# A change to a kernel

A Trainium2 kernel in Tile. Each change is traced through the code before it is run; then its result is given, and at the end why.

## The inputs

From the reference program:

~~~python
D_MODEL = 2048
BATCH = 1
SEQ = 256
DEPTH = 1
DEC_BATCH = 8
DEC_SEQ = 1
PAST_LEN = 2048
PAGE_SIZE = 128
N_MLSTM_HEADS = 4
MLSTM_DK = D_MODEL // 8
MLSTM_DV = D_MODEL // 4
MLSTM_QK = N_MLSTM_HEADS * MLSTM_DK
MLSTM_V = N_MLSTM_HEADS * MLSTM_DV
MLSTM_CHUNK = 64
HEAD_DIM = 64
N_Q_HEADS = D_MODEL // HEAD_DIM
N_KV_HEADS = 4
GROUP = N_Q_HEADS // N_KV_HEADS
ATT_Q = N_Q_HEADS * HEAD_DIM
ATT_KV = N_KV_HEADS * HEAD_DIM
WINDOW = 128
ROT_DIM = HEAD_DIM // 4
ROPE_THETA = 500000.0
D_FF = 11 * D_MODEL // 4
CONV_WIDTH = 3
EPS = 1e-6
D_IN = 2 * MLSTM_QK + 2 * MLSTM_V + 2 * N_MLSTM_HEADS + ATT_Q + 2 * ATT_KV + 2 * D_MODEL
kernel_name = "hybrid_mlstm_swa_sink_convffn_step"
_drawn_inputs = setup_inputs
def setup_inputs(seed: int = 0) -> dict:
    key = jax.random.key(seed)
    ks = jax.random.split(key, 24)
    f32 = jnp.float32
    L = DEPTH
    def nrm(k, shape, s):
        return jax.random.normal(k, shape, f32) * s
    return {
        "x_prompt": nrm(ks[0], (BATCH, SEQ, D_MODEL), 1.0),
        "x_sample": nrm(ks[1], (DEC_BATCH, DEC_SEQ, D_MODEL), 1.0),
        "state_mlstm_c": nrm(ks[2], (L, DEC_BATCH, N_MLSTM_HEADS, MLSTM_DV, MLSTM_DK), 0.1),
        "state_mlstm_n": nrm(ks[3], (L, DEC_BATCH, N_MLSTM_HEADS, MLSTM_DK), 0.1),
        "state_mlstm_m": nrm(ks[4], (L, DEC_BATCH, N_MLSTM_HEADS), 0.5),
        "cache_swa_k": nrm(ks[5], (L, DEC_BATCH, WINDOW, N_KV_HEADS, HEAD_DIM), 1.0),
        "cache_swa_v": nrm(ks[6], (L, DEC_BATCH, WINDOW, N_KV_HEADS, HEAD_DIM), 1.0),
        "state_ffn_conv": nrm(ks[7], (L, DEC_BATCH, CONV_WIDTH - 1, 2 * D_FF), 1.0),
        "g_pre_mix": 1.0 + nrm(ks[8], (L, D_MODEL), 0.05),
        "w_in": nrm(ks[9], (L, D_MODEL, D_IN), D_MODEL ** -0.5),
        "b_if": jnp.concatenate([-1.0 + nrm(ks[10], (L, N_MLSTM_HEADS), 0.1),
                                 3.0 + nrm(ks[11], (L, N_MLSTM_HEADS), 0.1)], axis=-1),
        "attn_sinks": nrm(ks[12], (L, N_Q_HEADS), 0.5),
        "w_branch_a": nrm(ks[13], (L, MLSTM_V, D_MODEL), MLSTM_V ** -0.5),
        "w_branch_b": nrm(ks[14], (L, ATT_Q, D_MODEL), ATT_Q ** -0.5),
        "w_out": nrm(ks[15], (L, D_MODEL, D_MODEL), D_MODEL ** -0.5),
        "g_post_mix": 1.0 + nrm(ks[16], (L, D_MODEL), 0.05),
        "g_pre_ffn": 1.0 + nrm(ks[17], (L, D_MODEL), 0.05),
        "w_up": nrm(ks[18], (L, D_MODEL, 2 * D_FF), D_MODEL ** -0.5),
        "w_conv": nrm(ks[19], (L, CONV_WIDTH, 2 * D_FF), CONV_WIDTH ** -0.5),
        "b_conv": nrm(ks[20], (L, 2 * D_FF), 0.02),
        "w_down": nrm(ks[21], (L, D_FF, D_MODEL), D_FF ** -0.5),
        "g_post_ffn": 1.0 + nrm(ks[22], (L, D_MODEL), 0.05),
    }
def setup_inputs(seed=0):
    import zlib
    import numpy as np
    out = dict(_drawn_inputs(seed))
    spreads = {}
    factors = {'attn_sinks': 4.85, 'b_conv': 3.44}
    for name, (base, spread) in spreads.items():
        noise = np.random.default_rng([zlib.crc32(name.encode()), seed]).standard_normal(out[name].shape)
        drawn = base * np.exp(spread * noise) if base else spread * noise
        out[name] = __import__('jax').numpy.asarray(drawn.astype(out[name].dtype))
    for name, factor in factors.items():
        out[name] = (out[name] * factor).astype(out[name].dtype)
    return out
~~~

## The kernel

This version passes the check below. Parts that the changes do not touch are left out, as marked.

~~~python
from contextlib import ExitStack
import numpy as np
import concourse.bacc as bacc
import concourse.bass as bass
import concourse.tile as tile
from concourse import mybir
from concourse.bass_utils import run_bass_kernel_spmd
F32 = mybir.dt.float32
F32R = mybir.dt.float32r
AF = mybir.ActivationFunctionType
ALU = mybir.AluOpType
AX = mybir.AxisListType
NOSYNC = mybir.DependencyInfo(mybir.DependencyClass.NoSync, mybir.DependencyReason.DATA)
PSUM = bass.MemoryType.PSUM
D = 2048
TP = 256
NB = 8
NT = TP + NB
KT = D // 128
DFF = 5632
FT = DFF // 128
EPS = 1e-6
PAST = 2048
NEG = -1.0e30
C_COS, C_SIN, C_MASK, C_UO, C_MGT, C_NEG3, C_SNK, C_SNKS, C_LEN = 0, 264, 528, 912, 1168, 1296, 1680, 1712, 1714
F_W, F_PAST, F_LEN = 0, 88 * 4, 88 * 4 + 88 * 16
def build(tc, a, o):
    nc = tc.nc
    V, S, G, T = nc.vector, nc.scalar, nc.gpsimd, nc.tensor
    with ExitStack() as ctx:
        wp = ctx.enter_context(tc.tile_pool(name="wp", bufs=3))
        up = ctx.enter_context(tc.tile_pool(name="up", bufs=28))
        cp = ctx.enter_context(tc.tile_pool(name="cp", bufs=6))
        kp = ctx.enter_context(tc.tile_pool(name="kp", bufs=1))
        tp = ctx.enter_context(tc.tile_pool(name="tp", bufs=2))
        pa = ctx.enter_context(tc.tile_pool(name="pa", bufs=4, space=PSUM))
        pm = ctx.enter_context(tc.tile_pool(name="pm", bufs=4, space=PSUM))
        dr = ctx.enter_context(tc.tile_pool(name="dr", bufs=1, space=bass.MemoryType.DRAM))
        def u(dt=F32, shape=(128, 4, NT), nm="u"):
            return up.tile(list(shape), dt, tag="u", name=nm)
        def cslot(shape, nm="cs"):
            return cp.tile(list(shape), F32, tag="c", name=nm)
        def bank(nm="m"):
            return pm.tile([128, 512], F32, tag="m", name=nm)
        def tmp(nm, shape=(128, NT), bufs=2, tag=None, dt=F32):
            return tp.tile(list(shape), dt, tag=tag or nm, name=nm, bufs=bufs)
        running, waiting = [], []
        clock = [0, 0]
        latest = [None, None]
        def paced(ins, engine):
            tc.add_manual_dep(ins.ins, latest[engine].ins.name, NOSYNC, reason="paced")
        def step():
            clock[0] += 1
            if waiting and clock[0] >= clock[1]:
                gen, gap = waiting.pop(0)
                clock[1] = clock[0] + gap
                running.append(gen)
            for gen in list(running):
                if next(gen, 1):
                    running.remove(gen)
        def launch(gen, gap=0):
            waiting.append((gen, gap))
        def drain():
            while running or waiting:
                clock[1] = 0
                step()
        def product(src, n, xh, xl, K, cuts=None, ahead=None):
            ps = [pa.tile([128, 512], F32, tag="a", name="acc") for _ in range(n)]
            if cuts is None:
                cuts = list(range(0, K, 8 // n)) + [K]
            for k0, k1 in zip(cuts, cuts[1:]):
                kn = k1 - k0
                if ahead:
                    ahead(k0, k1)
                with tc.high_priority(0 if ahead else 4000):
                    raw = wp.tile([128, 8, 128], F32, tag="raw", name="raw")
                    wh = wp.tile([128, 8, 128], F32R, tag="wh", name="wh")
                    wl = wp.tile([128, 8, 128], F32R, tag="wl", name="wl")
                    m = n * kn
                    nc.sync.dma_start(out=raw[:, :m, :].rearrange("p (n k) c -> p n k c", n=n),
                                      in_=src[:, :, k0:k0 + kn, :].rearrange("n p k c -> p n k c"))
                    latest[0] = S.copy(out=wh[:, :m, :], in_=raw[:, :m, :])
                    latest[1] = V.tensor_sub(out=wl[:, :m, :], in0=raw[:, :m, :], in1=wh[:, :m, :].bitcast(F32))
                for i in range(n):
                    for k in range(kn):
                        kt, w = k0 + k, i * kn + k
                        h, l = xh[kt // 4][:, kt % 4, :], xl[kt // 4][:, kt % 4, :]
                        T.matmul(ps[i][:, :NT], wh[:, w, :], h, start=kt == 0, stop=False)
                        T.matmul(ps[i][:, :NT], wh[:, w, :], l, start=False, stop=False)
                        T.matmul(ps[i][:, :NT], wl[:, w, :], h, start=False, stop=kt == K - 1)
                if kn == 8:
                    step()
            return [p[:, :NT] for p in ps]
        def one(src, j, xh, xl, K=KT):
            return product(src[j:j + 1], 1, xh, xl, K)[0]
        def split(hi, lo, src):
            S.copy(out=hi, in_=src)
            V.tensor_sub(out=lo, in0=src, in1=hi.bitcast(F32))
        xh, xl = [u(F32R, nm="xh") for _ in range(4)], [u(F32R, nm="xl") for _ in range(4)]
        xr = [u(nm="xr") for _ in range(4)]
        gv = kp.tile([128, 4, 16], F32, name="gv")
        WT = a["w_in"]
        T_QM, T_KM, T_VM, T_OM, T_QA, T_KA, T_GA, T_GB = 0, 8, 16, 32, 48, 64, 68, 84
        onec = kp.tile([128, 1], F32, name="onec")
        V.memset(onec, 1.0)
        epsc = kp.tile([128, 1], F32, name="epsc")
        V.memset(epsc, EPS)
        warm = tmp("warm", (128, NT), tag="t3", dt=F32R)
        V.memset(warm.bitcast(F32), 0.0)
        S.activation(out=tmp("w1", (128, 1)), in_=onec, func=AF.Sqrt)
        wb = bank("warm")
        for i in range(18):
            T.matmul(wb[:, :NT], warm[:, 0:128], warm, start=i == 0, stop=i == 17)
        def squares(ps, sq, k, n):
            for t, t0 in enumerate((0, 128, NT - 128)):
                T.matmul(ps[:, t:t + 1], sq[:, t0:t0 + 128], onec, start=k == 0 and t == 0, stop=k == n - 1 and t == 2,
                         skip_group_check=True)
        pend = []
        xacc = u(shape=(128, 2, NT), nm="xacc")
        def flush_squares():
            for k0, k1 in pend:
                xc = xr[k0 // 4][:, k0 % 4:k0 % 4 + k1 - k0, :]
                if k1 <= 2:
                    S.activation(out=xacc[:, k0:k1, :], in_=xc, func=AF.Square)
                else:
                    sq = u(shape=(128, 2, NT), nm="sq")
                    S.activation(out=sq, in_=xc, func=AF.Square)
                    V.tensor_add(out=xacc, in0=xacc, in1=sq)
            pend.clear()
        def load_x(k0, k1):
            nc.sync.dma_start(out=xr[k0 // 4][:, k0 % 4:k0 % 4 + k1 - k0, :], in_=a["x"][:, k0:k1, :])
            if k0 == 0:
                nc.sync.dma_start(out=gv, in_=a["g"])
            for k in range(k0, k1):
                xk, gk = xr[k // 4][:, k % 4, :], gv[:, 0, k:k + 1]
                hi, lo = xh[k // 4][:, k % 4, :], xl[k // 4][:, k % 4, :]
                S.activation(out=hi, in_=xk, func=AF.Copy, scale=gk)
                V.scalar_tensor_tensor(out=lo, in0=xk, scalar=gk, in1=hi.bitcast(F32),
                                       op0=ALU.mult, op1=ALU.subtract)
            flush_squares()
            pend.append((k0, k1))
        psk = product(WT[T_KA:T_KA + 4], 4, xh, xl, KT, [0, 1, 2, 4, 6, 8, 10, 12, 14, 16], load_x)
        flush_squares()
        kc = kp.tile([128, 256], F32, name="kc")
        ident, ones = kc[:, 0:128], kc[:, 128:256]
        kt_ = kp.tile([128, C_LEN], F32, tag="kbig", name="katt")
        bif = kp.tile([4, 2], F32, name="bif")
        ms = kp.tile([8, 4], F32, name="ms")
        d8 = kp.tile([8, 8], F32, name="d8")
# ... lines 150 to 156 left out
        UO = kt_[:, C_UO:C_UO + 256]
        snk, snks = kt_[:, C_SNK:C_SNK + 32], kt_[:, C_SNKS:C_SNKS + 1]
        kr_ = kp.tile([128, 768], F32R, tag="sA", name="kr_")
        Mgt_r, NEG_r, id_r, ones_r = kr_[:, 0:128], kr_[:, 128:512], kr_[:, 512:640], kr_[:, 640:768]
        V.tensor_copy(out=kr_[:, 0:512], in_=kt_[:, C_MGT:C_MGT + 512])
        V.tensor_copy(out=kr_[:, 512:768], in_=kc)
        def rstd_from(sqs, nm, ahead=5000):
            with tc.high_priority(ahead):
                ps = bank("rs")
                for i, sq in enumerate(sqs):
                    squares(ps, sq, i, len(sqs))
                q = tmp("rq", (128, 16), tag="rq")
                v, r, w = q[:, 0:3], q[:, 3:6], q[:, 6:9]
                S.activation(out=r, in_=ps[:, 0:3], func=AF.Sqrt, scale=1.0 / D, bias=epsc)
                V.tensor_scalar(out=v, in0=ps[:, 0:3], scalar1=1.0 / D, scalar2=EPS, op0=ALU.mult, op1=ALU.add)
                V.reciprocal(out=r, in_=r)
                V.tensor_mul(out=w, in0=r, in1=r)
                V.scalar_tensor_tensor(out=w, in0=w, scalar=-0.5, in1=v, op0=ALU.mult, op1=ALU.mult)
                V.scalar_tensor_tensor(out=r, in0=w, scalar=1.5, in1=r, op0=ALU.add, op1=ALU.mult)
                pb = bank("rb")[:, :NT]
                for t, (c0, c1, i0) in enumerate(((0, 128, 0), (128, 256, 0), (256, NT, 120))):
                    T.matmul(pb[:, c0:c1], r[:, t:t + 1].to_broadcast([128, 128]), ident[:, i0:i0 + c1 - c0],
                             start=True, stop=True)
                if not nm:
                    return pb
                sb = kp.tile([128, NT], F32, tag="rstd", name=nm)
                S.copy(out=sb, in_=pb)
                return sb
        def load_sqrt(src):
            S.activation(out=tmp("w1", (128, 1)), in_=src, func=AF.Sqrt)
        rstd = rstd_from([xacc[:, 0, :], xacc[:, 1, :]], "rstd")
        rot = list(range(8, 16)) + list(range(0, 8)) + list(range(16, 32))
        V.tensor_mul(out=cosT, in0=cosT, in1=rstd)
        V.tensor_mul(out=sinT, in0=sinT, in1=rstd)
        def rope(dst, src):
            kr, sh = tmp("kr", tag="t1"), tmp("sh", tag="t2")
            V.stream_shuffle(out=sh, in_=src, mask=rot)
            V.tensor_mul(out=kr, in0=src, in1=cosT)
            G.tensor_mul(out=sh, in0=sh, in1=sinT)
            G.tensor_add(out=dst, in0=kr, in1=sh)
        KZh, KZl = ([u(F32R, (128, 2, 2, 256), nm) for _ in range(2)] for nm in ("KZh", "KZl"))
        VHL = u(F32R, (128, 2, 4, 128), "VHL")
        kraw, kro = u(nm="kraw"), u(nm="kro")
        kvs = kp.tile([128, 4, NB], F32, name="kvs")
        for f in range(4):
            S.copy(out=kraw[:, f, :], in_=psk[f])
        for f in range(2):
            G.memset(KZh[f].bitcast(F32), 0.0)
            G.memset(KZl[f].bitcast(F32), 0.0)
        for f in range(2):
            rope(kro[:, f, :], kraw[:, f, :])
            for h in range(2):
                src = kro[64 * h:64 * h + 64, f, 0:TP]
                for par in range(2):
                    S.copy(out=KZh[f][64 * par:64 * par + 64, h, par, :], in_=src)
                for par in range(2):
                    V.tensor_sub(out=KZl[f][64 * par:64 * par + 64, h, par, :], in0=src,
                                 in1=KZh[f][64 * h:64 * h + 64, h, h, :].bitcast(F32))
        G.dma_start(out=o["k_new"], in_=kro[:, 0:2, 128:NT])
        for f in range(2):
            V.tensor_mul(out=kro[:, 2 + f, :], in0=kraw[:, 2 + f, :], in1=rstd)
            b = bank("vt")
            for t in range(2):
                T.transpose(b[:, 128 * t:128 * t + 128], kro[:, 2 + f, 128 * t:128 * t + 128], ident)
# ... lines 221 to 223 left out
        G.dma_start(out=o["v_new"], in_=kro[:, 2:4, 128:NT])
        V.tensor_copy(out=kvs, in_=kro[:, :, TP:NT])
# ... lines 226 to 384 left out
        ps = pa.tile([128, 512], F32, tag="a", name="acc")[:, :NT]
        for k0 in (0, 8):
            with tc.high_priority(4000):
                raw = wp.tile([128, 8, 128], F32, tag="raw", name="raw")
                wg = wp.tile([128, 8, 128], F32R, tag="wh", name="wh")
# ... lines 390 to 397 left out
        R_I, R_LF = gr[0:4, 0, :], gr[0:4, 1, :]
        t0, t1, t2, t3 = (gt[0:4, i, :] for i in range(4))
        rows = kp.tile([128, 4, 256], F32R, tag="sB", name="rows")
        G.memset(rows.bitcast(F32), 0.0)
        S.copy(out=t1, in_=ps[64:68, :])
        S.copy(out=t2, in_=ps[96:100, :])
        V.tensor_add(out=R_I, in0=ps[0:4, :], in1=t1)
        V.tensor_mul(out=R_I, in0=R_I, in1=rstd[0:4, :])
        V.tensor_scalar(out=R_I, in0=R_I, scalar1=bif[:, 0:1], scalar2=None, op0=ALU.add)
        V.tensor_add(out=t0, in0=ps[32:36, :], in1=t2)
        V.tensor_mul(out=t0, in0=t0, in1=rstd[0:4, :])
        gc = kp.tile([128, 4, 4], F32, name="gc")
        gch = kp.tile([128, 2, 4], F32R, name="gch")
        gcl = kp.tile([128, 2, 4], F32, name="gcl")
        sel = kp.tile([128, 4, 128], F32R, tag="sC", name="sel")
        for h in range(4):
            V.tensor_copy(out=sel[:, h, :], in_=ident[:, h:h + 1].to_broadcast([128, 128]))
        wd = kp.tile([128, 2, 4, 8], F32, name="wd")
        st = kp.tile([8, 4, 4], F32, name="st")
        mnew, wi, dc, em = (st[:, i, :] for i in range(4))
        def gates():
# ... lines 419 to 426 left out
            V.tensor_sub(out=t1, in0=t1, in1=t3)
            V.scalar_tensor_tensor(out=R_LF, in0=t0, scalar=0.0, in1=t1, op0=ALU.min, op1=ALU.add)
            yield
            V.tensor_tensor_scan(out=t0[:, 0:TP], data0=R_LF[:, 0:TP], data1=R_I[:, 0:TP], initial=0.0,
                                 op0=ALU.add, op1=ALU.max)
            G.dma_start(out=o["m_p"], in_=t0[:, TP - 1:TP])
            S.activation(out=t1[:, 0:TP], in_=t0[:, 0:TP], func=AF.Exp, scale=-1.0)
            V.tensor_scalar(out=t0[:, 0:TP], in0=t0[:, 0:TP], scalar1=-1.0, scalar2=None, op0=ALU.mult)
            split(rows[0:4, 0, :], rows[0:4, 1, :], t0[:, 0:TP])
            split(rows[0:4, 2, :], rows[0:4, 3, :], t1[:, 0:TP])
            yield
            yield
            yield
            b = bank("gt")
            for q, row in enumerate((R_I, R_LF)):
                for blk in range(2):
                    T.transpose(b[:, 8 * q + 4 * blk:8 * q + 4 * blk + 4], row[:, 128 * blk:128 * blk + 128], ident[0:4, 0:4])
                T.transpose(b[0:8, 16 + 4 * q:20 + 4 * q], row[:, TP:NT], ident[0:4, 0:4])
            gs = kp.tile([8, 2, 4], F32, name="gs")
# ... lines 446 to 448 left out
            lfm = kp.tile([8, 4], F32, name="lfm")
# ... lines 450 to 453 left out
            V.tensor_sub(out=dc, in0=lfm, in1=mnew)
            V.tensor_scalar(out=em, in0=mnew, scalar1=-1.0, scalar2=None, op0=ALU.mult)
            S.activation(out=st[:, 1:4, :], in_=st[:, 1:4, :], func=AF.Exp)
            dx = kp.tile([8, 2, 4, 8], F32, name="dx")
            for q, row in enumerate((wi, dc)):
                V.tensor_mul(out=dx[:, q], in0=row.unsqueeze(2).to_broadcast([8, 4, 8]),
                             in1=d8.unsqueeze(1).to_broadcast([8, 4, 8]))
            yield
            yield
            yield
            b = bank("gb8")
            T.matmul(b[:, 0:64], ones[0:8, :], dx.rearrange("p q h b -> p (q h b)"), start=True, stop=True)
            V.tensor_copy(out=wd, in_=b[:, 0:64].rearrange("p (q h b) -> p q h b", q=2, h=4))
        running.append(gates())
        Bp = []
        for c in range(4):
            t = u(nm="Bp")
            for i in range(4):
                ps = one(WT, T_GB + 4 * c + i, xh, xl)
                V.tensor_mul(out=t[:, i, :], in0=ps, in1=rstd)
            Bp.append(t)
        kqd = dr.tile([4, NB, 512], F32, name="kqd")
        ns = up.tile([8, 4, 256], F32, tag="u", name="ns")
        G.dma_start(out=ns, in_=a["n"])
        hmh, hml, wvs = [], [], []
        hS = kp.tile([128, 16, NB], F32, name="hS")
        oS = kp.tile([128, 16, NB], F32, name="oS")
        rds = kp.tile([128, 4, NB], F32, name="rds")
        wv = kp.tile([128, 16, NB], F32, name="wv")
        def qk_products(hd):
            qk = u(nm="qk")
            for i in range(2):
                ps = one(WT, T_QM + 2 * hd + i, xh, xl)
                V.tensor_mul(out=qk[:, i, :], in0=ps, in1=rstd)
            for i in range(2):
                ps = one(WT, T_KM + 2 * hd + i, xh, xl)
                V.scalar_tensor_tensor(out=qk[:, 2 + i, :], in0=ps, scalar=0.0625, in1=rstd,
                                       op0=ALU.mult, op1=ALU.mult)
            return qk
        def decay(hd, qk, box):
            b = bank("kq8")
            for i in range(4):
                T.transpose(b[0:8, 128 * i:128 * i + 128], qk[:, i, TP:NT], ident)
# ... lines 497 to 499 left out
            G.dma_start(out=kqd[hd], in_=kq8)
            b = bank("ktk")
            for t in range(2):
                for i in range(2):
                    T.transpose(b[:, 256 * t + 128 * i:256 * t + 128 * i + 128],
                                qk[:, 2 + i, 128 * t:128 * t + 128], ident)
            ktk = u(shape=(128, 2, 256), nm="ktk")
            S.copy(out=ktk, in_=b.rearrange("p (t d) -> p t d", t=2))
            wk = u(F32R, (128, 1024), nm="wk")
            Bh, Bl = wk[:, 0:384], wk[:, 384:768]
            for dst, src in ((Bh, gch.bitcast(F32)), (Bl, gcl)):
                V.tensor_scalar(out=dst[:, 0:256], in0=UO, scalar1=src[:, 0, hd:hd + 1], scalar2=None, op0=ALU.mult)
                V.tensor_scalar(out=dst[:, 256:384], in0=UO[:, 0:128], scalar1=src[:, 1, hd:hd + 1], scalar2=None,
                                op0=ALU.mult)
            yield
            yield
            Gb, Sb = bank("G"), bank("S")
            T.matmul(Gb[:, 0:384], Mgt_r, Bh, start=True, stop=False)
            T.matmul(Gb[:, 0:384], Mgt_r, Bl, start=False, stop=False)
            T.matmul(Gb[:, 0:384], id_r, NEG_r, start=False, stop=False)
            T.matmul(Gb[:, 128:256], ones_r, Bh[:, 256:384], start=False, stop=False)
            T.matmul(Gb[:, 128:256], ones_r, Bl[:, 256:384], start=False, stop=False)
            for x in range(2):
                T.matmul(Gb[:, 0:256], sel[:, hd, :], rows[:, x, :], start=False, stop=False)
            for x in range(2):
                T.matmul(Gb[:, 256:384], sel[:, hd, :], rows[:, x, 128:256], start=False, stop=x == 1)
            for i in range(2):
                T.matmul(Sb[:, 0:256], qk[:, 2 + i, 0:128], qk[:, i, 0:256], start=i == 0, stop=i == 1)
            for i in range(2):
                T.matmul(Sb[:, 256:384], qk[:, 2 + i, 128:256], qk[:, i, 128:256], start=i == 0, stop=i == 1)
            W = u(shape=(128, 1024), nm="W")
# ... lines 531 to 537 left out
            for t, (c0, wc) in enumerate(((256, 255), (640, 383))):
                hi, lo, wc = Rh[:, c0:c0 + 256], Rl[:, c0:c0 + 256], W[:, wc:wc + 1]
                S.activation(out=hi, in_=ktk[:, t, :], func=AF.Copy, scale=wc)
                V.scalar_tensor_tensor(out=lo, in0=ktk[:, t, :], scalar=wc, in1=hi.bitcast(F32),
                                       op0=ALU.mult, op1=ALU.subtract)
            nh = ns[:, hd, :]
            dn = tmp("dn", (8, 12))
            den, dd = dn[:, 0:1], dn[:, 4:12]
            V.tensor_scalar(out=nh, in0=nh, scalar1=dc[:, hd:hd + 1], scalar2=None, op0=ALU.mult)
            V.scalar_tensor_tensor(out=nh, in0=kq8[:, 256:512], scalar=wi[:, hd:hd + 1], in1=nh,
                                   op0=ALU.mult, op1=ALU.add)
            V.tensor_tensor_reduce(out=nj, in0=nh, in1=kq8[:, 0:256], scale=1.0, scalar=0.0, op0=ALU.mult,
                                   op1=ALU.add, accum_out=den)
            S.activation(out=den, in_=den, func=AF.Abs)
            V.tensor_max(out=den, in0=den, in1=em[:, hd:hd + 1])
            V.reciprocal(out=den, in_=den)
            V.tensor_scalar(out=dd, in0=d8, scalar1=den, scalar2=None, op0=ALU.mult)
            yield
            yield
            Db, nb = bank("den"), bank("n")
            for x, r in enumerate((Rh, Rl)):
                T.matmul(Db[:, 0:256], ones_r, r[:, 0:256], start=x == 0, stop=False)
                T.matmul(Db[:, 128:256], ones_r, r[:, 512:640], start=False, stop=x == 1)
            for x in range(2):
                T.matmul(Db[:, 256:512], sel[:, hd, :], rows[:, 2 + x, :], start=x == 0, stop=x == 1)
            for x, r in enumerate((Rh, Rl)):
                for c0 in (256, 640):
                    T.matmul(nb[:, 0:256], ones_r, r[:, c0:c0 + 256], start=x == 0 and c0 == 256,
                             stop=x == 1 and c0 == 640)
            T.matmul(nb[:, 256:264], ones[0:8, :], dd, start=True, stop=True)
            V.tensor_copy(out=rds[:, hd, :], in_=nb[:, 256:264])
# ... lines 569 to 573 left out
            V.reciprocal(out=rden, in_=rden)
            box += [Rh, Rl, rden]
        def memory(hd, vT, box):
            vh, vl = u(F32R, (128, 2, 512), "vh"), u(F32R, (128, 2, 512), "vl")
            for t in range(2):
                b = bank("vtk")
                for i in range(4):
                    T.transpose(b[:, 128 * i:128 * i + 128], vT[:, i, 128 * t:128 * t + 128], ident)
                split(vh[:, t, :], vl[:, t, :], b)
            V.tensor_mul(out=wv[:, 4 * hd:4 * hd + 4, :], in0=vT[:, :, TP:NT],
                         in1=wd[:, 0, hd, :].unsqueeze(1).to_broadcast([128, 4, 8]))
            wvs.append(hd)
            yield
            while len(box) < 3:
                yield
            Rh, Rl, rden = box[:3]
            h, cf = u(shape=(128, 4, 256), nm="h"), u(shape=(128, 4, 256), nm="cf")
            yield
            for j in range(4):
                b = bank("nc")
                dv = slice(128 * j, 128 * j + 128)
                for x, (vv, r) in enumerate(((vh, Rh), (vh, Rl), (vl, Rh))):
                    T.matmul(b, vv[:, 0, dv], r[:, 0:512], start=x == 0, stop=False)
                    T.matmul(b[:, 128:512], vv[:, 1, dv], r[:, 512:896], start=False, stop=x == 2)
                V.tensor_mul(out=h[:, j, :], in0=b[:, 0:256], in1=rden)
                S.copy(out=cf[:, j, :], in_=b[:, 256:512])
                yield
            G.dma_start(out=o["c_p"][hd], in_=cf)
            while len(box) < 4:
                yield
            so = box[3]
            V.tensor_mul(out=h, in0=h, in1=so[:, :, 0:TP])
            split(hmh[hd][:, :, 0:TP], hml[hd][:, :, 0:TP], h)
        nums = [kp.tile([128, 4, NB], F32, name=f"num{h}") for h in range(2)]
        def load_state(i):
            hd, bi = divmod(i, NB)
            if bi % 2 == 0:
                kb = cslot((128, 2, 512), "kb")
                G.dma_start(out=kb, in_=kqd[hd, bi:bi + 2, :].partition_broadcast(128))
                kbs.append(kb)
            Ct = cslot((128, 4, 256), "Ct")
            G.dma_start(out=Ct, in_=a["c"][hd, bi])
            cts.append(Ct)
        kbs, cts = [], []
        def states():
            for i in range(4 * NB):
                hd, bi = divmod(i, NB)
                num = nums[hd % 2]
                while len(wvs) <= hd:
                    yield
                if i == 0:
                    load_state(0)
                    for _ in range(3):
                        yield
                if i + 1 < 4 * NB:
                    while len(wvs) <= (i + 1) // NB:
                        yield
                    load_state(i + 1)
                kb, Ct = kbs[i // 2][:, bi % 2, :], cts[i]
                paced(S.activation(out=Ct, in_=Ct, func=AF.Copy, scale=wd[:, 1, hd, bi:bi + 1]), 0)
                for j in range(4):
                    V.scalar_tensor_tensor(out=Ct[:, j, :], in0=kb[:, 256:512], scalar=wv[:, 4 * hd + j, bi:bi + 1],
                                           in1=Ct[:, j, :], op0=ALU.mult, op1=ALU.add)
                    cj = tmp("cj", (128, 256), tag="t2")
                    V.tensor_tensor_reduce(out=cj, in0=Ct[:, j, :], in1=kb[:, 0:256], scale=1.0, scalar=0.0,
                                           op0=ALU.mult, op1=ALU.add, accum_out=num[:, j, bi:bi + 1])
                G.dma_start(out=o["c_s"][hd, bi], in_=Ct)
                if bi == NB - 1:
                    V.tensor_mul(out=hS[:, 4 * hd:4 * hd + 4, :], in0=num,
                                 in1=rds[:, hd, :].unsqueeze(1).to_broadcast([128, 4, 8]))
                for _ in range(3):
                    yield
            V.tensor_mul(out=hS, in0=hS, in1=oS)
            for hd in range(4):
                split(hmh[hd][:, :, TP:NT], hml[hd][:, :, TP:NT], hS[:, 4 * hd:4 * hd + 4, :])
        qk = qk_products(0)
        drain()
        for c in range(4):
            paced(S.activation(out=Bp[c], in_=Bp[c], func=AF.Sigmoid), 0)
        boxes = [[] for _ in range(4)]
        running.append(decay(0, qk, boxes[0]))
        for j in range(16):
            ps = one(a["wb"], j, hah, hal)
            V.tensor_mul(out=Bp[j // 4][:, j % 4, :], in0=ps, in1=Bp[j // 4][:, j % 4, :])
        running.append(states())
        for hd in range(4):
            if hd:
                qk = qk_products(hd)
                running.append(decay(hd, qk, boxes[hd]))
            vT = u(nm="vT")
            for i in range(4):
                ps = one(WT, T_VM + 4 * hd + i, xh, xl)
                V.tensor_mul(out=vT[:, i, :], in0=ps, in1=rstd)
            hmh.append(u(F32R, nm="hmh"))
            hml.append(u(F32R, nm="hml"))
            running.append(memory(hd, vT, boxes[hd]))
            so = u(nm="so")
            for i in range(4):
                ps = one(WT, T_OM + 4 * hd + i, xh, xl)
                V.tensor_mul(out=so[:, i, :], in0=ps, in1=rstd)
            S.activation(out=so, in_=so, func=AF.Sigmoid)
            V.tensor_copy(out=oS[:, 4 * hd:4 * hd + 4, :], in_=so[:, :, TP:NT])
            boxes[hd].append(so)
        ga = []
        for c in range(4):
            t = u(nm="ga")
            for i in range(4):
                ps = one(WT, T_GA + 4 * c + i, xh, xl)
                V.tensor_mul(out=t[:, i, :], in0=ps, in1=rstd)
            S.activation(out=t, in_=t, func=AF.Sigmoid)
            ga.append(t)
        drain()
        G.dma_start(out=o["n_s"], in_=ns)
        xs = []
        for c in range(4):
            t = cslot((128, 4, NT), "xs")
            G.dma_start(out=t, in_=a["x"][:, 4 * c:4 * c + 4, :])
            xs.append(t)
        fk = kp.tile([128, F_LEN], F32, tag="kbig", name="fk")
        G.dma_start(out=fk, in_=a["fk"])
        cw = fk[:, 0:352].rearrange("p (f w) -> p f w", w=4)
        past = fk[:, F_PAST:F_LEN].rearrange("p (f b w) -> p f b w", b=NB, w=2)
        pc = kp.tile([128, 88, NB], F32, tag="sA", name="pc")
        up_p = kp.tile([128, 88, 2], F32, tag="sC", name="up_p")
        pc2 = u(shape=(128, 88, NB), nm="pc2")
        G.tensor_mul(out=pc, in0=past[:, :, :, 0], in1=cw[:, :, 0:1].to_broadcast([128, 88, NB]))
        G.tensor_mul(out=pc2, in0=past[:, :, :, 1], in1=cw[:, :, 1:2].to_broadcast([128, 88, NB]))
        G.tensor_add(out=pc, in0=pc, in1=pc2)
        G.tensor_copy(out=past[:, :, :, 0], in_=past[:, :, :, 1])
        mxh, mxl = [], []
        for c in range(4):
            hi, lo = u(F32R, nm="mxh"), u(F32R, nm="mxl")
            for i in range(4):
                ps = one(a["wa"], 4 * c + i, hmh, hml)
                V.tensor_mul(out=ga[c][:, i, :], in0=ps, in1=ga[c][:, i, :])
                V.tensor_add(out=ga[c][:, i, :], in0=ga[c][:, i, :], in1=Bp[c][:, i, :])
                split(hi[:, i, :], lo[:, i, :], ga[c][:, i, :])
            mxh.append(hi)
            mxl.append(lo)
        def normed(w, K, xh, xl, gi, nm):
            acc = tmp("nacc", bufs=1)
            outs, last = [], []
            for j in range(16):
                if j % 4 == 0:
                    t = u(nm=nm)
                    outs.append(t)
                ps = one(w, j, xh, xl, K)
                sq = acc if j == 0 else tmp("nsq", tag="t2", bufs=2)
                with tc.high_priority(5000 if j == 15 else 0):
                    S.activation(out=sq, in_=ps, func=AF.Square)
                if j == 12:
                    load_sqrt(sq[:, 0:1])
                S.activation(out=t[:, j % 4, :], in_=ps, func=AF.Copy, scale=gv[:, gi, j:j + 1])
                if j >= 14:
                    last.append(sq)
                elif j:
                    G.tensor_add(out=acc, in0=acc, in1=sq)
            return outs, rstd_from([acc] + last, None)
        mog, r1 = normed(a["wo"], KT, mxh, mxl, 1, "mog")
        h2h, h2l = [u(F32R, nm="h2h") for _ in range(4)], [u(F32R, nm="h2l") for _ in range(4)]
        acc2 = u(shape=(128, 2, NT), nm="acc2")
        sq2 = [u(shape=(128, 4, NT), nm="sq2") for _ in range(3)]
        r1b = r1.unsqueeze(1).to_broadcast([128, 2, NT])
        with tc.high_priority(5000):
            for k0, k1 in ((0, 1), (1, 2), (2, 4), (4, 6), (6, 8), (8, 10), (10, 12), (12, 14), (14, 16)):
                m, x2 = (t[k0 // 4][:, k0 % 4:k0 % 4 + k1 - k0, :] for t in (mog, xs))
                V.tensor_mul(out=m, in0=m, in1=r1b[:, 0:k1 - k0, :])
                (V if k1 <= 4 else G).tensor_add(out=x2, in0=x2, in1=m)
                for k in range(k0, k1):
                    gk = gv[:, 2, k:k + 1]
                    xk, hi, lo = (t[k // 4][:, k % 4, :] for t in (xs, h2h, h2l))
                    S.activation(out=hi, in_=xk, func=AF.Copy, scale=gk)
                    V.scalar_tensor_tensor(out=lo, in0=xk, scalar=gk, in1=hi.bitcast(F32),
                                           op0=ALU.mult, op1=ALU.subtract)
        for c in range(8):
            x2 = xs[c // 2][:, 2 * (c % 2):2 * (c % 2) + 2, :]
            if c == 0:
                S.activation(out=acc2, in_=x2, func=AF.Square)
            else:
                sq = sq2[(c - 1) // 2 % 3][:, 2 * ((c - 1) % 2):2 * ((c - 1) % 2) + 2, :]
                S.activation(out=sq, in_=x2, func=AF.Square)
                G.tensor_add(out=acc2, in0=acc2, in1=sq)
        yh, yl = [], []
        Eb = kp.tile([128, 4, 2 + NT], F32, tag="sB", name="E")
        E = [Eb[:, i, :] for i in range(4)]
        V.memset(Eb[:, :, 0:2], 0.0)
        def conv(f, ps, e, nm):
            V.tensor_mul(out=e[:, 2:2 + NT], in0=ps, in1=r2)
            return conv2(f, e, nm)
        def conv2(f, e, nm):
            G.tensor_copy(out=up_p[:, f, :], in_=e[:, 256:258])
            G.tensor_copy(out=past[:, f, :, 1], in_=e[:, 258:266])
            c = tmp(nm, tag=nm)
            V.tensor_scalar(out=c, in0=e[:, 2:2 + NT], scalar1=cw[:, f, 2:3], scalar2=cw[:, f, 3:4],
                            op0=ALU.mult, op1=ALU.add)
            V.scalar_tensor_tensor(out=c[:, 0:TP], in0=e[:, 1:1 + TP], scalar=cw[:, f, 1:2], in1=c[:, 0:TP],
                                   op0=ALU.mult, op1=ALU.add)
            V.scalar_tensor_tensor(out=c[:, 0:TP], in0=e[:, 0:TP], scalar=cw[:, f, 0:1], in1=c[:, 0:TP],
                                   op0=ALU.mult, op1=ALU.add)
            V.tensor_add(out=c[:, TP:NT], in0=c[:, TP:NT], in1=pc[:, f, :])
            return c
        r2 = None
        for j in range(FT):
            if j % 4 == 0:
                yh.append(u(F32R, nm="yh"))
                yl.append(u(F32R, nm="yl"))
            if j == 0:
                first = product(a["wu"][0:4], 4, h2h, h2l, KT)
                for e, ps in zip(E, first):
                    S.copy(out=e[:, 2:2 + NT], in_=ps)
                first = [e[:, 2:2 + NT] for e in E]
                first.append(one(a["wu"], 4, h2h, h2l))
                r2 = rstd_from([acc2[:, 0, :], acc2[:, 1, :]], "r2", 0)
            pg = first[2 * j] if j < 3 else one(a["wu"], 2 * j, h2h, h2l)
            cg = conv(j, pg, E[2 * (j % 2)], "t1")
            S.activation(out=cg, in_=cg, func=AF.Gelu_apprx_tanh)
            pv = first[2 * j + 1] if j < 2 else one(a["wu"], 2 * j + 1, h2h, h2l)
            cv = conv(FT + j, pv, E[2 * (j % 2) + 1], "t2")
            V.tensor_mul(out=cv, in0=cv, in1=cg)
            split(yh[-1][:, j % 4, :], yl[-1][:, j % 4, :], cv)
            if j % 22 == 21:
                for q in (0, FT):
                    fs = slice(q + j - 21, q + j + 1)
                    G.dma_start(out=o["conv_s"][:, fs], in_=past[:, fs])
        G.dma_start(out=o["conv_p"], in_=up_p)
        fo, r3 = normed(a["wdn"], FT, yh, yl, 3, "fog")
        r3b = r3.unsqueeze(1).to_broadcast([128, 2, NT])
        for c in range(8):
            k0 = 2 * (c % 2)
            f, x2 = fo[c // 2][:, k0:k0 + 2, :], xs[c // 2][:, k0:k0 + 2, :]
            V.tensor_mul(out=f, in0=f, in1=r3b)
            (G if c in (0, 2, 4, 5, 6) else V).tensor_add(out=f, in0=f, in1=x2)
            nc.sync.dma_start(out=o["y"][:, 2 * c:2 * c + 2, :], in_=f)
def tiles(w):
    k, n = w.shape
    return np.ascontiguousarray(w.reshape(k // 128, 128, n // 128, 128).transpose(2, 1, 0, 3))
def fold(v):
    return np.ascontiguousarray(v.reshape(v.shape[:-1] + (v.shape[-1] // 128, 128)))
def host_inputs(i):
# ... lines 813 to 815 left out
    A = {}
# ... lines 817 to 823 left out
    A["wa"], A["wb"], A["wo"] = (tiles(i[n][0]) for n in ("w_branch_a", "w_branch_b", "w_out"))
    wu = tiles(i["w_up"][0])
    A["wu"] = wu.reshape(2, FT, 128, 16, 128).transpose(1, 0, 2, 3, 4).reshape(88, 128, 16, 128)
    A["wdn"] = tiles(i["w_down"][0])
    g = np.stack([i[n][0] for n in ("g_pre_mix", "g_post_mix", "g_pre_ffn", "g_post_ffn")])
# ... lines 829 to 850 left out
    U = (r[:, None] <= r[None]).astype(f)
# ... lines 852 to 854 left out
    katt = np.concatenate([np.tile(cos, (2, 1)), np.tile(sin, (2, 1)), mask, U, np.ones((128, 128), f), Mgt, negt,
                           np.zeros((128, 128), f), negt,
                           np.tile(sk[None], (128, 1)), np.tile(sk, 4)[:, None], np.zeros((128, 1), f)], 1)
# ... lines 858 to 862 left out
OUTS = {"y": (128, 16, NT), "c_p": (4, 128, 4, 256), "n_p": (4, 256), "m_p": (4, 1),
# ... lines 864 to 887 left out
def kernel(**inputs):
    arrays = host_inputs({k: np.asarray(v) for k, v in inputs.items()})
    nc = bacc.Bacc("TRN2", target_bir_lowering=False, num_devices=1)
    a = {k: nc.dram_tensor("in_" + k, v.shape, mybir.dt.from_np(v.dtype), kind="ExternalInput").ap()
         for k, v in arrays.items()}
    o = {k: nc.dram_tensor("out_" + k, s, F32, kind="ExternalOutput").ap() for k, s in OUTS.items()}
    with tile.TileContext(nc) as tc:
        build(tc, a, o)
    r = run_bass_kernel_spmd(nc, [{"in_" + k: v for k, v in arrays.items()}], core_ids=[0])
    return host_outputs({k: r.results[0]["out_" + k] for k in OUTS})
~~~

## The check

Each version is built for the chip and then run in the instruction-level simulator with its race detector on. The run must end, and the outputs must be finite and agree with the reference within bounds. A version can fail by a data race, a semaphore race, a deadlock, NaN or inf, wrong values, a read of memory that it has not written, or a refusal by the build. The simulator fills memory that was never written with NaN and refuses most reads of bytes that still belong to an earlier tile. Tile gives a tile its slot at its first write; tiles of one tag take their slots in the order in which the code first writes them, while other ready work may be reordered; a deadlock over slots is found when the kernel is built.

## Change 1, to the kernel above

~~~diff
--- before.py
+++ after.py
@@ -11,6 +11,7 @@
 ALU = mybir.AluOpType
 AX = mybir.AxisListType
 NOSYNC = mybir.DependencyInfo(mybir.DependencyClass.NoSync, mybir.DependencyReason.DATA)
+LATE = 1
 PSUM = bass.MemoryType.PSUM
 D = 2048
 TP = 256
@@ -46,9 +47,9 @@
             return tp.tile(list(shape), dt, tag=tag or nm, name=nm, bufs=bufs)
         running, waiting = [], []
         clock = [0, 0]
-        latest = [None, None]
-        def paced(ins, engine):
-            tc.add_manual_dep(ins.ins, latest[engine].ins.name, NOSYNC, reason="paced")
+        latest, chain = [None, None], []
+        def paced(ins, first):
+            tc.add_manual_dep(ins.ins, first.ins.name, NOSYNC, reason="paced")
         def step():
             clock[0] += 1
             if waiting and clock[0] >= clock[1]:
@@ -64,7 +65,7 @@
             while running or waiting:
                 clock[1] = 0
                 step()
-        def product(src, n, xh, xl, K, cuts=None, ahead=None):
+        def product(src, n, xh, xl, K, cuts=None, ahead=None, behind=()):
             ps = [pa.tile([128, 512], F32, tag="a", name="acc") for _ in range(n)]
             if cuts is None:
                 cuts = list(range(0, K, 8 // n)) + [K]
@@ -81,6 +82,9 @@
                                       in_=src[:, :, k0:k0 + kn, :].rearrange("n p k c -> p n k c"))
                     latest[0] = S.copy(out=wh[:, :m, :], in_=raw[:, :m, :])
                     latest[1] = V.tensor_sub(out=wl[:, :m, :], in0=raw[:, :m, :], in1=wh[:, :m, :].bitcast(F32))
+                    if k0 == 4:
+                        for w, b in zip(latest, behind):
+                            paced(w, b)
                 for i in range(n):
                     for k in range(kn):
                         kt, w = k0 + k, i * kn + k
@@ -167,12 +171,12 @@
                     squares(ps, sq, i, len(sqs))
                 q = tmp("rq", (128, 16), tag="rq")
                 v, r, w = q[:, 0:3], q[:, 3:6], q[:, 6:9]
-                S.activation(out=r, in_=ps[:, 0:3], func=AF.Sqrt, scale=1.0 / D, bias=epsc)
+                first = S.activation(out=r, in_=ps[:, 0:3], func=AF.Sqrt, scale=1.0 / D, bias=epsc)
                 V.tensor_scalar(out=v, in0=ps[:, 0:3], scalar1=1.0 / D, scalar2=EPS, op0=ALU.mult, op1=ALU.add)
                 V.reciprocal(out=r, in_=r)
                 V.tensor_mul(out=w, in0=r, in1=r)
                 V.scalar_tensor_tensor(out=w, in0=w, scalar=-0.5, in1=v, op0=ALU.mult, op1=ALU.mult)
-                V.scalar_tensor_tensor(out=r, in0=w, scalar=1.5, in1=r, op0=ALU.add, op1=ALU.mult)
+                chain[:] = [first, V.scalar_tensor_tensor(out=r, in0=w, scalar=1.5, in1=r, op0=ALU.add, op1=ALU.mult)]
                 pb = bank("rb")[:, :NT]
                 for t, (c0, c1, i0) in enumerate(((0, 128, 0), (128, 256, 0), (256, NT, 120))):
                     T.matmul(pb[:, c0:c1], r[:, t:t + 1].to_broadcast([128, 128]), ident[:, i0:i0 + c1 - c0],
@@ -475,7 +479,7 @@
         kqd = dr.tile([4, NB, 512], F32, name="kqd")
         ns = up.tile([8, 4, 256], F32, tag="u", name="ns")
         G.dma_start(out=ns, in_=a["n"])
-        hmh, hml, wvs = [], [], []
+        hmh, hml, wvs, finals = [], [], [], []
         hS = kp.tile([128, 16, NB], F32, name="hS")
         oS = kp.tile([128, 16, NB], F32, name="oS")
         rds = kp.tile([128, 4, NB], F32, name="rds")
@@ -589,16 +593,34 @@
             Rh, Rl, rden = box[:3]
             h, cf = u(shape=(128, 4, 256), nm="h"), u(shape=(128, 4, 256), nm="cf")
             yield
+            terms = ((vh, Rh), (vh, Rl), (vl, Rh))
+            late = hd >= LATE
             for j in range(4):
                 b = bank("nc")
                 dv = slice(128 * j, 128 * j + 128)
-                for x, (vv, r) in enumerate(((vh, Rh), (vh, Rl), (vl, Rh))):
-                    T.matmul(b, vv[:, 0, dv], r[:, 0:512], start=x == 0, stop=False)
-                    T.matmul(b[:, 128:512], vv[:, 1, dv], r[:, 512:896], start=False, stop=x == 2)
+                n = 256 if late else 512
+                for x, (vv, r) in enumerate(terms):
+                    T.matmul(b[:, 0:n], vv[:, 0, dv], r[:, 0:n], start=x == 0, stop=False)
+                    T.matmul(b[:, 128:n], vv[:, 1, dv], r[:, 512:384 + n], start=False, stop=x == 2)
                 V.tensor_mul(out=h[:, j, :], in0=b[:, 0:256], in1=rden)
-                S.copy(out=cf[:, j, :], in_=b[:, 256:512])
+                if not late:
+                    S.copy(out=cf[:, j, :], in_=b[:, 256:512])
                 yield
-            G.dma_start(out=o["c_p"][hd], in_=cf)
+            def final():
+                for j in range(0, 4, 2):
+                    b = bank("cf")
+                    for i in range(2):
+                        dv = slice(128 * (j + i), 128 * (j + i) + 128)
+                        for x, (vv, r) in enumerate(terms):
+                            for t, c0 in enumerate((256, 640)):
+                                T.matmul(b[:, 256 * i:256 * i + 256], vv[:, t, dv], r[:, c0:c0 + 256],
+                                         start=x + t == 0, stop=x + t == 3)
+                    S.copy(out=cf[:, j:j + 2, :], in_=b.rearrange("p (i d) -> p i d", i=2))
+                G.dma_start(out=o["c_p"][hd], in_=cf)
+            if late:
+                finals.append(final)
+            else:
+                G.dma_start(out=o["c_p"][hd], in_=cf)
             while len(box) < 4:
                 yield
             so = box[3]
@@ -630,7 +652,7 @@
                         yield
                     load_state(i + 1)
                 kb, Ct = kbs[i // 2][:, bi % 2, :], cts[i]
-                paced(S.activation(out=Ct, in_=Ct, func=AF.Copy, scale=wd[:, 1, hd, bi:bi + 1]), 0)
+                paced(S.activation(out=Ct, in_=Ct, func=AF.Copy, scale=wd[:, 1, hd, bi:bi + 1]), latest[0])
                 for j in range(4):
                     V.scalar_tensor_tensor(out=Ct[:, j, :], in0=kb[:, 256:512], scalar=wv[:, 4 * hd + j, bi:bi + 1],
                                            in1=Ct[:, j, :], op0=ALU.mult, op1=ALU.add)
@@ -649,7 +671,7 @@
         qk = qk_products(0)
         drain()
         for c in range(4):
-            paced(S.activation(out=Bp[c], in_=Bp[c], func=AF.Sigmoid), 0)
+            paced(S.activation(out=Bp[c], in_=Bp[c], func=AF.Sigmoid), latest[0])
         boxes = [[] for _ in range(4)]
         running.append(decay(0, qk, boxes[0]))
         for j in range(16):
@@ -728,13 +750,16 @@
                     last.append(sq)
                 elif j:
                     G.tensor_add(out=acc, in0=acc, in1=sq)
+            for final in finals:
+                final()
+            finals.clear()
             return outs, rstd_from([acc] + last, None)
         mog, r1 = normed(a["wo"], KT, mxh, mxl, 1, "mog")
         h2h, h2l = [u(F32R, nm="h2h") for _ in range(4)], [u(F32R, nm="h2l") for _ in range(4)]
         acc2 = u(shape=(128, 2, NT), nm="acc2")
         sq2 = [u(shape=(128, 4, NT), nm="sq2") for _ in range(3)]
         r1b = r1.unsqueeze(1).to_broadcast([128, 2, NT])
-        with tc.high_priority(5000):
+        with tc.high_priority(3000):
             for k0, k1 in ((0, 1), (1, 2), (2, 4), (4, 6), (6, 8), (8, 10), (10, 12), (12, 14), (14, 16)):
                 m, x2 = (t[k0 // 4][:, k0 % 4:k0 % 4 + k1 - k0, :] for t in (mog, xs))
                 V.tensor_mul(out=m, in0=m, in1=r1b[:, 0:k1 - k0, :])
@@ -778,7 +803,7 @@
                 yh.append(u(F32R, nm="yh"))
                 yl.append(u(F32R, nm="yl"))
             if j == 0:
-                first = product(a["wu"][0:4], 4, h2h, h2l, KT)
+                first = product(a["wu"][0:4], 4, h2h, h2l, KT, behind=chain)
                 for e, ps in zip(E, first):
                     S.copy(out=e[:, 2:2 + NT], in_=ps)
                 first = [e[:, 2:2 + NT] for e in E]
~~~

### Trace

**Step 1, the hunks.**
- `LATE = 1` is a new constant.
- `latest, chain = [None, None], []`, and `paced(ins, first)` now takes an instruction instead of an index. No buffers.
- `product(..., behind=())`: at `k0 == 4`, NoSync edges go onto the copy writing `wh` and the subtraction writing `wl`.
- `rstd_from`: the Sqrt and the last Vector operation are stored in `chain`.
- `finals` list added.
- `memory`: for `hd >= 1` only columns 0:256 of each "nc" bank are computed. `final()` uses "cf" banks (pool `pm`, tag "m") and reads `vh`, `vl`, `Rh`, `Rl`; it writes `cf` (pool `up`, tag "u") and output `c_p`.
- `states` and the Sigmoid loop: `paced` calls pass `latest[0]`.
- `normed`: runs and clears `finals` before `rstd_from`.
- Priority 5000 becomes 3000 for the block after the first `normed`.
- The first `wu` product takes `behind=chain`.

**Step 2, the `paced` signature.** Do all callers match? The two old callers now pass `latest[0]`, the instruction the old index 0 selected. The new caller passes `w, b`, both instructions. The edge is added from the same arguments. Closed.

**Step 3, `behind=chain`.** Could these edges form a cycle? At the first `wu` product, n = 4, so cuts are 0, 2, 4, ... and `k0 == 4` occurs once. `zip(latest, chain)` pairs the ScalarE copy with the ScalarE Sqrt, and the Vector subtraction with the last Vector operation of the rstd chain. The preceding `rstd_from` call is the one ending `normed` for `wo`, so both come earlier in program order. They do not need `wu` weights. Both pairs stay on one engine, so NoSync order has a queue to hold it. Closed.

**Step 4, matmul columns.** With `n = 256`, the first matmul covers b[:, 0:256] from `r[:, 0:256]`. The second writes b[:, 128:256] from `r[:, 512:640]`, because 384 + 256 = 640: 128 columns on both sides. With n = 512 the source is 512:896, 384 columns against 128:512, as before. `h` reads only 0:256, all started at x = 0. Closed.

**Step 5, `final` arithmetic and groups.** Old columns 256:512 accumulated `vv[:, 0]` with `r[:, 256:512]` and `vv[:, 1]` with `r[:, 640:896]`. The new c0 values 256 and 640 match. For each i, start is set only at x = t = 0 and stop at x = 2, t = 1 (sum 3). x = 2, t = 0 gives 2, and x = 1, t = 1 gives 2, so no early stop. Two groups share a bank in sequence. The second start clears the bits but not the data of the first, which is already complete, as the Trainium skill's PSUM page states for `first_mm`. Columns are disjoint. Closed.

**Step 6, closure capture.** Does `final` see the right head? Each `memory` generator has its own frame, so `hd`, `cf`, `terms` belong to that head. `b` inside `final` is local. Closed.

**Step 7, slot lifetime in "u".** The pool has `bufs=28`. `vh` and `vl` of heads 1, 2 and 3 are now read by `final()`, which is issued only inside the first `normed`, after the 16 `wo` products. Previously they were released after the head's fourth "nc" pass. The same holds for `Rh` and `Rl`. Their allocation is in the left-out part of `decay`, so their tag is not visible. They are wide: slices reach 640 + 256 = 896 columns, 3,584 bytes each. `cf` for late heads is first written in `final`, so it takes its slot late and is not counted.

Can 28 slots carry this at head 3? Tiles that must be live when head 3 starts:
- `xh`, `xl`: 8, read by head 3's products and all `T_GA` products.
- `Bp`: 4, read in the `wa` loop.
- `ns`: 1 (`up.tile([8, 4, 256], F32, tag="u", ...)`), read by the DMA to `n_s` after `drain()`.
- `hmh`, `hml` for heads 0 to 2: 6, read by the `wa` products.
- `vh`, `vl` for heads 1 and 2: 4, held for `final`.

That is 23 without any `Rh` or `Rl`.

**Step 8, the count followed through head 3.** If `Rh` and `Rl` are tag "u", heads 1 and 2 add 4, giving 27. `qk` of head 3 makes 28. `decay(3)` then needs `ktk` while `qk` is still needed by the S matmuls (`T.matmul(Sb[:, 0:256], qk[:, 2 + i, 0:128], ...`). `ktk` would be the 29th tile. Nothing among the 28 is released without first passing it: `xh` is needed by later products, and the held `vh`, `vl` wait for `final`, which waits for `wo`, which waits for `wa`, which waits for head 3's `hmh`.

Does it depend on the unseen tag? Take the other case. While head 3's `h` is multiplied by `so`, live tiles are 8 + 4 + 1 + 6 + 6 (`vh`, `vl` for three heads) = 25, with `h` and `so` 27. After the multiply `so` is freed; `h`, `hmh[3]` and `hml[3]` bring it to 28. That would just fit if neither `Rh` nor `Rl` of any head used "u". A single "u" tile among them, retained until `final`, makes 29.

**Step 9, can they sit elsewhere?** Printed pools take up 28 × 4,224 = 118,272 bytes, wp 9 × 4,096 = 36,864 and cp 6 × 4,224 = 25,344 bytes, totalling 180,480 per partition. The skill's SBUF page gives about 208 KiB usable, so about 32,400 bytes remain. Printed `kp` tiles take a great part: kbig 7,040, sB 4,256, sA 3,072, sC 2,816, the rest several KiB more, and `tp` needs its own. A pair of 3,584-byte tiles outside "u" would strain that remainder; `decay`'s neighbours `wk`, `W`, `ktk` are all `u(...)`. The "u" reading is by far the likelier, though unproved by a printed line.

**Step 10, could reordering rescue it?** Could `ga` products run early and free `xh`? Their results go into `t = u(nm="ga")`, first written in code order after head 3's tiles, and the four `pa` banks soon fill. `final` cannot run early either: its `cf` tile's first write comes after the `wa` and `wo` tiles of the same tag. No release breaks the cycle.

**Step 11, the `wa` stage.** With `Rh`, `Rl` in "u", `hmh`/`hml` 8, `Bp` 4, `ga` 4 and held 12 already equal 28. `pc2` and the first `mxh` then have no slot. This is a second block, independent of the first.

**Step 12, remaining places.** The priority change alters order only among ready work. The "cf" banks rotate through four `pm` slots, each released after its copy. In `normed`, `finals` is empty on the second call. None adds a fault.

**Step 13, weighing.** The arithmetic and PSUM use hold. The slot cycle in "u" at head 3 comes first and is met on every schedule, with `wa` blocked behind it; the one gap is the unseen tag of `Rh` and `Rl`. The forecast is a deadlock over slots, found at build.

Verdict before the run: it deadlocks (chance of passing: 7 in 100).

### Result

The version deadlocked.

~~~text
DeadlockException: Deadlock detected!
Tile E_12026 (needed by I-12027, InstMemset from kernel.py::784) is waiting for a slot of tag 'sB' of pool 'kp' (bufs=1); all of that tag's slots are held by rows_2070.
Tile fk_9741 (needed by I-9742, InstDMACopy from kernel.py::715) is waiting for a slot of tag 'kbig' of pool 'kp' (bufs=1); all of that tag's slots are held by katt_435.
Tile k8_7942 (needed by I-7943, InstTensorCopy from kernel.py::503) is waiting for a slot of tag 'u' of pool 'up' (bufs=28); all of that tag's slots are held by Bp_2089, Bp_2498, Bp_2839, Bp_3226, Rh_6002, Rh_7020, Rl_6003, Rl_7021, hmh_5220, hmh_6228, hmh_7246, hml_5221, hml_6229, hml_7247, ns_3555, qk_7603, vh_6262, vh_7280, vl_6263, vl_7281, xh_78, xh_79, xh_80, xh_81, xl_82, xl_83, xl_84, xl_85.
Tile acc_8267 (needed by I-8274, InstMatmult from kernel.py::92) is waiting for a slot of tag 'a' of pool 'pa' (bufs=4); all of that tag's slots are held by acc_7890, acc_7988, acc_8105, acc_8186.
Tile wh_8407 (needed by I-8410, InstTensorCopy from kernel.py::83) is waiting for a slot of tag 'wh' (without tag= or offset=, a tile's tag is its name) of pool 'wp' (bufs=3); all of that tag's slots are held by wh_8269, wh_8316, wh_8369.
Tile raw_8540 (needed by I-8543, InstDMACopy from kernel.py::81) is waiting for a slot of tag 'raw' (without tag= or offset=, a tile's tag is its name) of pool 'wp' (bufs=3); all of that tag's slots are held by raw_8406, raw_8446, raw_8500.
If the tiles on a line above must be live at the same time, raise bufs= for their tag or give some of them another tag.
  line 919, in kernel: with tile.TileContext(nc) as tc:
~~~

## Trying a fix

Steps 7 and 8 found this: `k8_7942` is refused a "u" slot, the 28 holders including `vh`, `vl`, `Rh`, `Rl` of heads 1 and 2. `LATE = 1` keeps those eight for `final`. A repair must release them before head 3; deferring only the last head does.

~~~diff
--- before.py
+++ after.py
@@ -12,5 +12,5 @@
 AX = mybir.AxisListType
 NOSYNC = mybir.DependencyInfo(mybir.DependencyClass.NoSync, mybir.DependencyReason.DATA)
-LATE = 1
+LATE = 3
 PSUM = bass.MemoryType.PSUM
 D = 2048
~~~

Heads 0 to 2 release their tiles as before the change; head 3 alone waits. The tightest place is `ga`: 8 `xh`/`xl`, 4 `Bp`, 8 `hmh`/`hml`, 4 held and 4 `ga` make 28, so the fourth `ga` tile needs `ns` gone. Its DMA to `n_s` needs no `ga` result and can be reordered ahead. With `LATE = 2` four more would not fit. The `wa` stage peaks near 23. The exact fit is the risk. Chance of passing: 85 in 100.

The patched version passed the check.

The pass shows that deferring head 3 alone fits; the patched version was not run on a chip. The patch cures the fault for the check but gives up the deferral for heads 1 and 2. "must release them" is too strong: freeing other slots or giving tiles another tag could serve. The pass does not bear out the try's exact fit at `ga`. The "cf" matmuls of head 3 write banks and wait for no `wo` result, so once the earlier banks of tag "m" are free they can be reordered ahead and release the four held tiles. So the fourth `ga` tile need not wait for `ns`, and that `LATE = 2` "would not fit" is not shown; it was not tried.

## Why change 1 failed

The deciding rule: Tile gives a slot at a tile's first write and frees it only after its last reader, so a deferred reader holds its slots until it can run. Here its "cf" banks come in code order after the banks of `decay(3)`, which waits for one of those slots. Before the change, each head's "nc" passes also computed the columns for `cf`, so `memory` held the last reads of `vh`, `vl`, `Rh` and `Rl`, and the slots of heads 1 and 2 came back without waiting for `decay(3)`.

On a chip. The build stops while the instructions are being ordered, so no program exists and nothing reaches a chip.

The trace in hindsight. Steps 7 and 8 decided it: their 23, 27 and 28 hold, though the 27 and 28 rest on the left-out `Rh`/`Rl` tag; the message settles that as 'u'.

Step 8, "`ktk` would be the 29th tile": the message names another tile, likely created in the left-out lines of `decay`.

Step 9, "sC 2,816": `sel` takes 4 × 128 × 4 = 2,048 bytes and `up_p` 704, so the printed users need 2,048.

Step 10, on `final`: the matmuls that would free the retained tiles write banks, not `cf`; what holds them back is that the "cf" banks of tag "m" come in code order after the banks of `decay(3)`. For the same reason Step 8's chain from `final` through `wo` and `wa` is not what holds `vh` and `vl`.

Step 11, "independent of the first": once head 3's own banks are free, the four "m" banks can take the "cf" matmuls of heads 1 and 2, which frees eight of the 12 held tiles, so a second block at `wa` is not shown.

To carry over. When a change defers the last reader of pooled tiles, as `final()` does here, recount that tag's live tiles at every later stage before the deferred read, and check whether the read itself waits, by its data or by the code order of a tag, behind a tile that needs one of those slots.
